# A change to a kernel

A Trainium2 kernel in raw Bass. Each change is traced through the code before it is run; then its result is given, and at the end why.

## The inputs

From the reference program:

~~~python
D_MODEL = 1024
BATCH = 1
SEQ = 256
DEPTH = 1
HEAD_DIM = 64
BLK = 128
A_GROUPS = ((128, 1), (512, 4), (2048, 16))
A_HEADS = 4
B_Q_HEADS = 8
B_KV_HEADS = 2
B_WINDOW = 128
C_HEADS = 4
N_BRANCH = 3
NUM_BUCKETS = 32
MAX_DISTANCE = max(w for w, _ in A_GROUPS)
D_FF = 4 * D_MODEL
CONV_WIDTH = 3
EPS = 1e-6
A_WIDTH = A_HEADS * HEAD_DIM
B_WIDTH = B_Q_HEADS * HEAD_DIM
C_WIDTH = C_HEADS * HEAD_DIM
B_GROUP = B_Q_HEADS // B_KV_HEADS
N_A_GROUP_HEADS = len(A_GROUPS) * A_HEADS
N_BIAS_HEADS = N_A_GROUP_HEADS + B_Q_HEADS
A_QKV_COLS = 3 * N_A_GROUP_HEADS * HEAD_DIM
B_Q_COLS = B_WIDTH
B_KV_COLS = 2 * B_KV_HEADS * HEAD_DIM
C_QKV_COLS = 3 * C_WIDTH
GATE_COLS = N_BRANCH * D_MODEL
OFF_B_Q = A_QKV_COLS
OFF_B_KV = OFF_B_Q + B_Q_COLS
OFF_C = OFF_B_KV + B_KV_COLS
OFF_GATE = OFF_C + C_QKV_COLS
IN_COLS = OFF_GATE + GATE_COLS
SCALE = HEAD_DIM ** -0.5
DEPTH_2 = 2
NA_HEADS = 8
GQA_Q_HEADS = 8
GQA_KV_HEADS = 2
GRID_W = 64
NA_WIN_ROWS = 8
NA_WIN_COLS = 16
def setup_inputs(seed=0):
    out = dict(first_inputs(seed))
    for name, value in second_inputs(seed + 1).items():
        if name != "x":
            out[name + "_2"] = value
    return out
def setup_inputs(seed=0):
    import zlib
    import numpy as np
    out = dict(_drawn_inputs(seed))
    spreads = {}
    factors = {'sinks': 4.972,
     'conv_b': 3.249,
     'norm_mix_2': 8.0,
     'gate_bias_2': 8.0,
     'qk_norm_2': 8.0,
     'na_rpb_2': 6.713,
     'swa_sink_2': 8.0,
     'norm_ffn_2': 8.0}
    for name, (base, spread) in spreads.items():
        noise = np.random.default_rng([zlib.crc32(name.encode()), seed]).standard_normal(out[name].shape)
        drawn = base * np.exp(spread * noise) if base else spread * noise
        out[name] = __import__('jax').numpy.asarray(drawn.astype(out[name].dtype))
    for name, factor in factors.items():
        out[name] = (out[name] * factor).astype(out[name].dtype)
    return out
~~~

## The kernel

This version passes the check below. Parts that the changes do not touch are left out, as marked.

~~~python
from contextlib import ExitStack, contextmanager
import numpy as np
import concourse.bass as bass
from concourse import mybir
F32 = mybir.dt.float32
F32R = mybir.dt.float32r
BF16 = mybir.dt.bfloat16
U32 = mybir.dt.uint32
ACT = mybir.ActivationFunctionType
ALU = mybir.AluOpType
AX = mybir.AxisListType
P = 128
D = 1024
S = 256
TT = S // P
KC = D // P
HD = 64
SCALE = HD ** -0.5
EPS = 1e-6
NEG = -1e30
LOWEST = -3.0e38
GC = 256
GW = KC * GC
# ... lines 24 to 26 left out
IN_QKV, IN_GATE, BR, WO = 15, 12, 4, 4
# ... lines 28 to 32 left out
G_FF = G_WO + WO
# ... lines 34 to 38 left out
LG_PQ = LG_WO + WO
# ... lines 40 to 50 left out
WO_ORDER = [(0, 0), (1, 0), (0, 1), (1, 1)] + [(g, h) for g in range(2, WO) for h in range(2)]
# ... lines 52 to 55 left out
EARLY = 2
# ... lines 57 to 74 left out
P_G1, P_G2, P_BG, P_CV, P_SK, P_POST, P_FPOST, P_END = np.cumsum(
    [0, KC, KC, 24, FF_BLOCKS * 8, B_H, D, D]).tolist()
Q_G, Q_BG, Q_SK, Q_QKN, Q_GF, Q_KEYS, Q_END = np.cumsum(
    [0, KC, 16, NQ, QKW, D, 2 * NKEY]).tolist()
# ... lines 79 to 81 left out
class Chain:
    def __init__(self, eng, sem):
        self.eng, self.sem, self.base, self.n = eng, sem, 0, 0
    def step(self, ins):
        self.n += 1
        return ins.then_inc(self.sem, 1)
    def sync(self):
        self.eng.wait_ge(self.sem, self.base + self.n)
    def link(self, ins):
        self.step(ins)
# ... lines 92 to 99 left out
        before = self.base + self.n
# ... lines 101 to 105 left out
def view(ap, *dims):
    return bass.AP(tensor=ap.tensor, offset=ap.offset, ap=[list(ap.ap[0])] + [list(d) for d in dims])
def build(nc, x_in, wstream, consts, onehot, relb, par1, par2, rpb, experts, out):
    ctx = ExitStack()
    with ctx:
        def sb(name, shape, dt=F32):
            return ctx.enter_context(nc.sbuf_tensor(name, shape, dt))
        def sem(name):
            return ctx.enter_context(nc.semaphore(name))
        X = sb("x", [P, TT, D])
        HN = sb("h_norm", [P, TT, D])
# ... lines 117 to 121 left out
        PAR = sb("params", [P, max(P_END, Q_END)])
        SMALL = sb("small", [P, 512])
# ... lines 124 to 128 left out
        ps = ctx.enter_context(nc.psum_tensor("ps", [P, 8 * 512], F32))
# ... lines 130 to 141 left out
        before = CONST[:, C_BM:C_BM + S]
# ... lines 143 to 145 left out
        PT, w0 = carve(work, w0, 16, P)
        O, w0 = carve(work, w0, TT, D)
        LG = (LG0, work[:, w0:w0 + 2056])
        MT, w0 = carve(work, w0, KC, S)
        Y, w0 = carve(work, w0, TT, D)
        GT, w0 = carve(work, w0, 24, S)
        ring = work[:, 0:RING * 2 * D].rearrange("p (r n) -> p r n", r=RING)
# ... lines 153 to 182 left out
        SC, c0 = carve(arena, c0, ROUTES, 2, NKEY)
        keys, c0 = carve(arena, c0, 2, NKEY)
        cand, c0 = carve(arena, c0, TOPK * TOPK)
        eqA, c0 = carve(arena, c0, TOPK * TOPK)
        eqB, c0 = carve(arena, c0, TOPK * TOPK)
        sv, c0 = carve(arena, c0, 2, TOPK)
        siF, c0 = carve(arena, c0, 2, TOPK)
        topv, c0 = carve(arena, c0, TOPK)
        abF, c0 = carve(arena, c0, 2, TOPK)
# ... lines 192 to 198 stand in the diff
        ga = SMALL[:, 176:176 + RING]
        gw8 = SMALL[:, 192:192 + RING]
        lbase = SMALL[:, 208:209]
        esum, ersum, topneg = SMALL[:, 216:217], SMALL[:, 217:218], SMALL[:, 218:219]
        DIAG, _ = carve(arena, c0 + 5 * TOPK, RING, P)
        junk = HN
        def bank(b, n=1):
            return ps[:, b * 512:(b + n) * 512]
        def two(t, b):
# ... lines 208 to 210 left out
        half_done = sem("half_done")
# ... lines 212 to 218 left out
        wo_taken = sem("wo_taken")
        br_taken = sem("branch_taken")
        zeroed = sem("zeroed")
        erow_ready, erow_copied, erow_stored = sem("erow_ready"), sem("erow_copied"), sem("erow_stored")
        bias_loaded = sem("bias_loaded")
        bias_turned, bias_taken = sem("bias_turned"), sem("bias_taken")
        dve_step, route_step = sem("dve_step"), sem("route_step")
        x_ready = sem("x_ready")
        low_scores, llow_scores = sem("low_scores"), sem("layer_low_scores")
        scores_ready, logits_ready, probs_ready = sem("scores_ready"), sem("logits_ready"), sem("probs_ready")
# ... lines 229 to 239 stand in the diff
        set_used = [sem(f"set_used{i}") for i in range(SETS)]
        dots_ready, gelu_ready, w_ready, diag_ready = sem("dots_ready"), sem("gelu_ready"), sem("w_ready"), sem("diag_ready")
        acc_ready = sem("acc_ready")
        pool_passed, dve_passed = sem("pool_waits_passed"), sem("dve_waits_passed")
        class Norm:
            def __init__(self, name):
                self.sq = sem(name + "_squares")
                self.var = sem(name + "_var")
                self.std = sem(name + "_std")
                self.rstd = sem(name + "_rstd")
                self.hn = sem(name + "_normed")
                self.xp = sem(name + "_transposed")
                self.hi = sem(name + "_hi")
                self.hT = sem(name + "_hT")
        n_attn, n_post, n_ffn, n_fpost = Norm("n_attn"), Norm("n_post"), Norm("n_ffn"), Norm("n_fpost")
# ... lines 255 to 281 stand in the diff
                for t in range(TT):
                    nc.vector.scalar_tensor_tensor(out=HN[:, t, :], in0=X[:, t, :], scalar=rstd[:, t:t + 1],
                                                   in1=gain_tok, op0=ALU.mult, op1=ALU.mult).then_inc(nm.hn, 1)
            if first is not None:
                split_lo(dve, first, at)
            for b in range(4):
                dve.wait_ge(nm.hi, 4 * l + b + 1)
                if gain_fm is None:
                    ins = nc.vector.tensor_tensor(two(FL, b), bank(b), two(FH, b), ALU.subtract)
                else:
                    for c in (2 * b, 2 * b + 1):
                        ins = nc.vector.scalar_tensor_tensor(out=FL[:, c, :], in0=ps[:, c * S:(c + 1) * S], scalar=gain_fm[:, c:c + 1],
                                                             in1=FH[:, c, :], op0=ALU.mult, op1=ALU.subtract)
                ins.then_inc(nm.hT, 1)
            if first is not None:
                for n in range(first + 1, first + SLOTS):
                    split_lo(dve, n, at)
        def norm_act_hi(act, nm, l, gain_fm, first=None, at=0):
            if first is not None:
                split_hi(act, first, at)
            for b in range(4):
                act.wait_ge(nm.xp, 4 * l + b + 1)
                if gain_fm is None:
                    ins = nc.scalar.activation(two(FH, b), bank(b), ACT.Copy)
                else:
                    for c in (2 * b, 2 * b + 1):
                        ins = nc.scalar.activation(FH[:, c, :], ps[:, c * S:(c + 1) * S], ACT.Copy, scale=gain_fm[:, c:c + 1])
                ins.then_inc(nm.hi, 1)
            if first is not None:
                for n in range(first + 1, first + SLOTS):
                    split_hi(act, n, at)
        def keep_warm(pe, turns, b=4):
            with pe.Fori(0, turns):
                for _ in range(4):
                    nc.tensor.matmul(bank(b), ZERO[:, 0:P], ZERO[:, :], start=True, stop=True)
        def norm_pe(pe, nm, l):
            pe.wait_ge(nm.hn, l * TT + TT)
            for b in range(4):
                for c in (2 * b, 2 * b + 1):
                    for t in range(TT):
# ... lines 322 to 337 stand in the diff
            return ps[:, t * D:(t + 1) * D]
        def split_hi(act, n, at=0):
            per = 0 if isinstance(at, int) else at.landed
            base = 0 if isinstance(at, int) else at.halves
            act.wait_ge(w_landed[n % SLOTS], per + 16 * (n // SLOTS + 1))
            if n >= SLOTS:
                act.wait_ge(half_done, base + n - SLOTS + 1)
            nc.scalar.activation(WH[:, n % SLOTS, :], W[:, n % SLOTS, :], ACT.Copy).then_inc(w_hi, 1)
        def split_lo(dve, n, at=0):
# ... lines 347 to 349 left out
        def split_pe(pe, n, at=0):
# ... lines 351 to 364 left out
        def group_fm(pe, g, b, at=0, parts=(range(KC),), also=None, done=0):
# ... lines 366 to 376 left out
        def half_tok(pe, n, b, h, at=0, also=None):
# ... lines 378 to 380 left out
            for t in range(TT):
                for c in range(h * HC, (h + 1) * HC):
                    if also and t == 0:
                        also(c)
                    ins = product(ps[:, b * 512 + t * GC:b * 512 + (t + 1) * GC], feat(c, t * P, P), cols(w, c % HC * GC, GC),
                                  False, c == KC - 1 and t == TT - 1)
            ins.then_inc(half_done, 1)
        def group_tok(pe, g, b, at=0, also=None):
# ... lines 389 to 395 left out
        class Batch:
            def __init__(self, at, fill, rows, width, q, col, kind, bias=None, sink=None):
                self.at, self.fill, self.rows, self.width, self.q, self.col = at, fill, rows, width, q, col
                self.kind, self.bias, self.sink = kind, bias, sink
                self.n = len(rows)
                self.wide = width + (sink is not None)
# ... lines 402 to 408 left out
        def scores_pe(pe, A, b, l=0):
# ... lines 410 to 412 left out
            for r, (pieces, _) in enumerate(b.rows):
# ... lines 414 to 425 left out
        def transposes_pe(pe, A, fill, sources, l, fills=None):
            for f in fills or range(-(-len(sources) // 4)):
# ... lines 428 to 430 left out
                for j, src in enumerate(sources[4 * f:4 * f + 4]):
                    ins = nc.tensor.transpose(ps[:, (4 + n % 2) * 512 + j * P:(4 + n % 2) * 512 + (j + 1) * P], src, ident)
# ... lines 433 to 442 left out
        def values_pe(pe, A, b, l=0):
# ... lines 444 to 446 left out
            for r, (_, vals) in enumerate(b.rows):
                for k, v in enumerate(vals):
                    ins = nc.tensor.matmul(out[:, r * HD:(r + 1) * HD], PT[:, r * per + k, :], v,
                                           start=k == 0, stop=k == per - 1)
            ins.then_inc(A.pTr, 1)
        def logits_dve(dve, ch, A, b, l=0):
            if b.sink is not None:
                ch.step(nc.vector.tensor_copy(b.L[:, :, b.width:], b.sink.unsqueeze(2)))
            dve.wait_ge(A.scores, l * A.batches + b.at + 1)
            src, dst, bias = b.ps, b.L[:, :, 0:b.width], b.bias
            if len(bias.shape) == 3 and bias.shape[1] != b.n:
                src = ps[:, 0:b.n * b.width].rearrange("p (n w) -> p n w", n=bias.shape[1])
                dst = LG[b.turn][:, 0:b.n * b.width].rearrange("p (n w) -> p n w", n=bias.shape[1])
            ch.link(nc.vector.scalar_tensor_tensor(out=dst, in0=src, scalar=SCALE, in1=bias,
                                                   op0=ALU.mult, op1=ALU.add))
            nc.vector.tensor_reduce(negm[b.turn][:, 0:b.n], b.L, AX.X, ALU.max, negate=True).then_inc(A.logits, 1)
        def probs_act(act, A, b, half, l=0):
            if half == 0:
                act.wait_ge(A.logits, l * A.batches + b.at + 1)
            for r in range(half * b.n // 2, (half + 1) * b.n // 2):
                ins = nc.scalar.activation(b.L[:, r, :], b.L[:, r, :], ACT.Exp, bias=negm[b.turn][:, r:r + 1],
                                           accum_out=sums[b.turn][:, r:r + 1])
            if half:
                ins.then_inc(A.probs, 1)
        def probs_dve(dve, ch, A, b, fills, l=0):
            transposed_dve(dve, A, b.fill, b.blocks, PT.rearrange("p k n -> p (k n)"), l, fills)
            if b.kind == "softmax" and fills[0] == 0:
                ch.step(nc.vector.reciprocal(rsum[b.turn][:, 0:b.n], sums[b.turn][:, 0:b.n]))
        def heads_dve(dve, ch, A, b, l=0):
            n = b.values
            dve.wait_ge(A.pTr, l * A.fills + n + 1)
            dst, src = O[:, b.q, b.col:b.col + b.n * HD], bank(4 + n % 2)[:, 0:b.n * HD]
            if b.kind == "softmax":
                ch.sync()
                nc.vector.tensor_tensor(dst.rearrange("p (n d) -> p n d", n=b.n), src.rearrange("p (n d) -> p n d", n=b.n),
                                        view(rsum[b.turn], [1, b.n], [0, HD]), ALU.mult).then_inc(A.pTt, 1)
            else:
                nc.vector.tensor_copy(dst, src).then_inc(A.pTt, 1)
# ... lines 485 to 490 left out
        def stick_dve(dve, ch, A, b):
            n, w = b.n * b.width, b.width
            prod = Y.rearrange("p t d -> p (t d)")[:, 8:8 + b.n * (w + 1)].rearrange("p (n w) -> p n w", n=b.n)
            zeros = Y.rearrange("p t d -> p (t d)")[:, 1100:1100 + w]
            ch.step(nc.vector.memset(prod[:, :, w:], 1.0))
            ch.step(nc.vector.memset(zeros, 0.0))
# ... lines 497 to 499 left out
            ch.link(nc.vector.tensor_tensor(k3, k3, view(mask, [0, b.n], [1, w]), ALU.max))
            for r in range(b.n):
                ch.step(nc.vector.tensor_tensor_scan(prod[:, r, 0:w][:, ::-1], k3[:, r, ::-1], zeros, 1.0,
                                                     ALU.mult, ALU.add))
            ch.sync()
            b3 = beta[b.turn][:, 0:n].rearrange("p (n w) -> p n w", n=b.n)
            ch.link(nc.vector.tensor_tensor(b3, b3, prod[:, :, 1:], ALU.mult))
            mask = before[:, S - w:S]
            nc.vector.tensor_tensor(b3, b3, view(mask, [0, b.n], [1, w]), ALU.mult).then_inc(A.probs, 1)
# ... lines 509 to 512 left out
        def heads_parts(eng, A, fill, l, fills):
            for f in fills:
                n = fill + f
                src = bank(6 + f if f < EARLY else 4 + n % 2)
                if eng is nc.scalar:
                    eng.wait_ge(A.pTr, l * A.fills + n + 1)
                    nc.scalar.activation(two(FH, f), src, ACT.Copy).then_inc(heads_hi, 1)
                else:
                    eng.wait_ge(heads_hi, l * 4 + (0 if isinstance(l, int) else 4) + f + 1)
                    nc.vector.tensor_tensor(two(FL, f), src, two(FH, f), ALU.subtract).then_inc(A.pTt, 1)
        def turn_heads(pe, A, fill, l, fills):
# ... lines 524 to 527 left out
            for f in fills:
                for j, src in enumerate(tiles[4 * f:4 * f + 4]):
                    ins = nc.tensor.transpose(ps[:, (6 + f) * 512 + j * P:(6 + f) * 512 + (j + 1) * P], src, ident)
                ins.then_inc(A.pTr, 1)
        def early_heads_pe(pe, A, b, taken, l=0):
            pe.wait_ge(*taken)
# ... lines 534 to 563 left out
        def merge_dve(dve, ch, A, fill, g0, n_br, gates, l=0, at=0):
# ... lines 565 to 567 left out
            def merge(g):
# ... lines 569 to 572 left out
                tmp = PT.rearrange("p k n -> p (k n)")[:, (g % 2) * 1024:(g % 2) * 1024 + (n_br - 1) * 512]
                for j in range(n_br):
                    ins = nc.vector.tensor_tensor(dst if j == 0 else tmp[:, (j - 1) * 512:j * 512], bank(b + j),
                                                  two(GT[:, KC * j:KC * (j + 1), :], g), ALU.mult)
                    if j < n_br - 1:
                        ch.step(ins)
# ... lines 579 to 581 left out
                for j in range(1, n_br):
                    ins = nc.vector.tensor_tensor(dst, dst, tmp[:, (j - 1) * 512:j * 512], ALU.add)
# ... lines 584 to 599 left out
        def wo_pe(pe, gates, g0, l=0, at=0):
            done = 0 if isinstance(l, int) else l * BR + BR
            for n, (g, h) in enumerate(WO_ORDER):
                if g < 2:
                    pe.wait_ge(*gates)
                elif h == 0:
                    pe.wait_ge(wo_taken, g - 1 if isinstance(l, int) else l * (WO - 1) + WO + g - 1)
# ... lines 607 to 618 left out
        def rows_a(heads, q):
            rows = []
            for h in heads:
                hs = [(g * A_H + h) for g in range(A_G)]
                rows.append(([(half(aqT, j // 2, j % 2, slice(q * P, (q + 1) * P)),
                               half(akT, j // 2, j % 2, slice(0, (q + 1) * P))) for j in hs],
                             [av[:, k, j * HD:(j + 1) * HD] for j in hs for k in range(q + 1)]))
            return rows
        a_blocks = biasA.rearrange("p h g w -> p (h g) w")
        add1(rows=rows_a(range(4), 0), width=3 * P, q=0, col=0, kind="softmax", bias=a_blocks[:, :, P:S])
        for h in (0, 2):
            add1(rows=rows_a((h, h + 1), 1), width=3 * S, q=1, col=h * HD, kind="softmax",
                 bias=a_blocks[:, 3 * h:3 * h + 6, :])
        for q in range(TT):
            rows = [([(half(bqT, h % 4, h // 4, slice(q * P, (q + 1) * P)),
                       bkT[HD * (h // 4):HD * (h // 4 + 1), 0:(q + 1) * P])],
                     [bv[:, k, HD * (h // 4):HD * (h // 4 + 1)] for k in range(q + 1)]) for h in range(B_H)]
            add1(rows=rows, width=(q + 1) * P, q=q, col=A_H * HD, kind="softmax",
                 bias=biasB[:, :, (1 - q) * P:S], sink=PAR[:, P_SK:P_SK + B_H])
        for q in range(TT):
            rows = [([(half(cqT, h // 2, h % 2, slice(q * P, (q + 1) * P)),
                       half(ckT, h // 2, h % 2, slice(0, (q + 1) * P)))],
                     [cv[:, k, h * HD:(h + 1) * HD] for k in range(q + 1)]) for h in range(C_H)]
            add1(rows=rows, width=(q + 1) * P, q=q, col=(A_H + B_H) * HD, kind="stick")
# ... lines 643 to 660 left out
        for kind in range(2):
            for q in range(TT):
                rows = []
                for h in range(NQ):
# ... lines 665 to 670 left out
                    rows.append(([(half(qkT, c, part, slice(q * P, (q + 1) * P)), half(qkT, k, part, slice(0, S)))], vals))
                if kind == 0:
                    bias, sink = naB[:, :, (2 - 2 * q) * GRID_W:(2 - 2 * q) * GRID_W + S], None
                else:
                    bias = view(CONST[:, C_SW + q * S:C_SW + q * S + S], [0, NQ], [1, S])
                    sink = PAR[:, Q_SK:Q_SK + NQ]
                batches2.append(Batch(len(batches2), sum(QK_FILLS) + sum(b.fills for b in batches2), rows=rows, width=S, q=q,
# ... lines 678 to 689 left out
        def _(sp):
            sp.dma_start(X[:, :, :], x_in.rearrange("(t p) d -> p t d", p=P)).then_inc(x_loaded, 16)
# ... lines 692 to 702 left out
            sp.wait_ge(x_ready, 2 * TT + 3 * LAYERS)
            sp.dma_start(out.rearrange("(t p) d -> p t d", p=P), X[:, :, :]).then_inc(out_stored, 16)
            sp.wait_ge(out_stored, 16)
        @block.gpsimd
        def _(pool):
# ... lines 708 to 717 left out
            with pool.Fori(0, LAYERS) as l:
# ... lines 719 to 721 left out
                cos = view(CONST[:, C_COS:C_COS + 1], [32, TT], [0, 10], [1, 32])
                sin = view(CONST[:, C_SIN:C_SIN + 1], [32, TT], [0, 10], [1, 32])
                r4 = [rots[j // 2][:, j % 2, :].rearrange("p (t h d) -> p t h d", t=TT, h=10) for j in range(4)]
                for j, (a, c) in enumerate(((x1, cos), (x2, sin), (x1, sin), (x2, cos))):
                    nc.gpsimd.tensor_tensor(r4[j], a, c, ALU.mult).then_inc(turned_parts, 1)
                wait_alone(pool, turned_parts, l * 4 + 4, pool_passed)
                nc.gpsimd.tensor_tensor(x1, r4[0], r4[1], ALU.subtract).then_inc(qk_ready, 1)
                nc.gpsimd.tensor_tensor(x2, r4[2], r4[3], ALU.add).then_inc(qk_ready, 1)
# ... lines 730 to 744 left out
        def _(pe):
# ... lines 746 to 822 left out
            with pe.Fori(0, LAYERS) as l:
# ... lines 824 to 856 left out
                norm_pe(pe, n_peer, l)
                def key_scores(h):
# ... lines 859 to 861 left out
                    for t in range(TT):
                        for s in range(2):
                            ins = nc.tensor.matmul(ps[:, (4 + h % 2) * 512 + (t * 2 + s) * NKEY:(4 + h % 2) * 512 + (t * 2 + s + 1) * NKEY],
                                                   pqT[:, 2 * h + s, t * P:(t + 1) * P],
                                                   PAR[:, Q_KEYS + s * NKEY:Q_KEYS + (s + 1) * NKEY], start=True, stop=True)
                    ins.then_inc(sc_done, 1)
                for j in range(L_PQ):
                    if j >= 2:
                        pe.wait_ge(lproj_taken, l * N2 + L_PROJ + L_GATE + j - 1)
                    group_fm(pe, G_LAYER + LG_PQ + j, 6 + j % 2, at, also=(
                        lambda c: c % 2 or pe.wait_ge(n_peer.hT, l * 4 + c // 2 + 1)) if j == 0 else None)
# ... lines 873 to 875 left out
                for t in range(TT):
                    for h in range(2):
                        nc.tensor.matmul(bank(2 * t + h), ZERO[:, 0:P], ZERO[:, :], start=True, stop=False)
                    with pe.Fori(0, PH * PASSES) as i:
                        use = l * USES + i + t * PH * PASSES
                        for q in range(SETS):
                            pe.wait_ge(diag_ready, use * SETS + q + 1)
                            for r in range(q * SET, (q + 1) * SET):
                                for h in range(2):
                                    ins = nc.tensor.matmul(bank(2 * t + h), DIAG[:, r, :], ring[:, r, D + h * 512:D + (h + 1) * 512],
# ... lines 886 to 891 left out
        def _(act):
            act.dma_start(relb_sb[0:NB_BUCKETS + 1, :], relb).then_inc(bias_in, 16)
            act.dma_start(ohot[0:NB_BUCKETS + 1, :], onehot).then_inc(bias_in, 16)
            act.dma_start(PAR[:, 0:P_CV], par1[:, 0:P_CV]).then_inc(gains1_loaded, 16)
            act.dma_start(PAR[:, P_CV:P_END], par1[:, P_CV:P_END]).then_inc(par1_loaded, 16)
            act.wait_ge(x_loaded, 16)
            norm_act(act, n_attn, stream, 0, rows=True)
# ... lines 899 to 905 left out
            norm_act_hi(act, n_attn, 0, PAR[:, P_G1:P_G1 + KC], first=0)
# ... lines 907 to 913 left out
            def take1(g):
                act.wait_ge(half_done, 2 * g + 2)
                src = bank(6 + g % 2)
                t2 = src.rearrange("p (t n) -> p t n", t=TT)
# ... lines 918 to 921 left out
                elif g < 9:
                    ins = nc.scalar.activation(av[:, :, (g - 6) * GC:(g - 5) * GC], t2, ACT.Copy)
                elif g < 11:
                    ins = nc.scalar.activation(bqT[:, 2 * (g - 9):2 * (g - 8), :], t2, ACT.Copy)
                elif g == 11:
                    nc.scalar.activation(bkT, src[:, 0:S], ACT.Copy)
                    ins = nc.scalar.activation(bv, src[:, S:2 * S].rearrange("p (t n) -> p t n", t=TT), ACT.Copy)
                elif g < 15:
                    ins = nc.scalar.activation((cqT, ckT, cv)[g - 12], t2, ACT.Copy)
                else:
                    for j in range(2):
                        f = 2 * (g - G_GATE) + j
                        ins = nc.scalar.activation(GT[:, f, :], t2[:, j, :], ACT.Identity, bias=PAR[:, P_BG + f:P_BG + f + 1])
                ins.then_inc(proj_taken, 1)
            def gates_act(count, taken):
                act.wait_ge(*taken)
# ... lines 938 to 950 left out
                elif what[0] == "S":
                    for b, half in due:
                        probs_act(act, AT1, b, half)
                    due = []
                    stick_act(act, AT1, what[1])
                elif what[0] == "O":
                    heads_parts(nc.scalar, AT1, what[1].fill + what[1].copies, 0, range(EARLY))
            gates_act(3 * KC, (proj_taken, IN_QKV + IN_GATE))
            merge_act(act, AT1, fill_o1, G_BR)
# ... lines 960 to 967 stand in the diff
                act.wait_ge(half_done, done)
                for gv in range(2):
                    ins = nc.scalar.activation(ffacc[:, j, gv, :], bank(6 + j)[:, gv * S:(gv + 1) * S], ACT.Identity,
                                               scale=cvw(gv, 2), bias=cvw(gv, 3))
                ins.then_inc(ff_init, 1)
            def ff_gelu_act(blk, j):
                act.wait_ge(ff_conv, blk + 1)
                nc.scalar.activation(ffacc[:, j, 0, :], ffacc[:, j, 0, :], ACT.Gelu_apprx_tanh).then_inc(ff_gelu, 1)
            def static_taps(n):
                return lambda gv, k: PAR[:, P_CV + n * 8 + gv * 4 + k:P_CV + n * 8 + gv * 4 + k + 1]
# ... lines 978 to 985 left out
            with act.Fori(0, FF_BLOCKS // 2 - 1) as i:
                at = At(i, F_BODY)
                split_hi(act, F_HALF + 6, at)
                for j in range(2):
                    def taps(gv, k):
                        return PAR[:, bass.ds(i * 16 + (P_CV + 16 + j * 8 + gv * 4 + k), 1)]
                    split_hi(act, F_HALF + 7 + 2 * j, at)
                    act.wait_ge(ff_prod, i * 2 + j + 1)
                    ff_init_act(j, taps, at.halves + F_HALF + 6 + 2 * j)
                    split_hi(act, F_HALF + 8 + 2 * j, at)
                    ff_gelu_act(i * 2 + 2 + j, j)
# ... lines 997 to 1003 stand in the diff
                def load():
                    act.dma_start(PAR[:, 0:Q_SK], par2[l, :, 0:Q_SK]).then_inc(gains2_loaded, 16)
                    act.dma_start(PAR[:, Q_SK:Q_END], par2[l, :, Q_SK:Q_END]).then_inc(par2_loaded, 16)
                    act.dma_start(naB, na_rows[l]).then_inc(na_loaded, 16)
                root_table(302)
                norm_act(act, n_mix, stream, l, ready=l * 3 + TT, between=load, rows=True)
                act.wait_ge(gains2_loaded, l * 16 + 16)
                norm_act_hi(act, n_mix, l, PAR[:, Q_G:Q_G + KC], first=L_HALF, at=at)
                def take2(g):
                    act.wait_ge(half_done, at.halves + L_HALF + 2 * g + 2)
                    t2 = bank(6 + g % 2).rearrange("p (t n) -> p t n", t=TT)
                    if g < 6:
                        ins = nc.scalar.activation(QK[:, :, g * GC:(g + 1) * GC], t2, ACT.Copy)
                    elif g == 6:
                        nc.scalar.activation(QK[:, :, 6 * GC:6 * GC + P], t2[:, :, 0:P], ACT.Copy)
                        ins = nc.scalar.activation(vb, t2[:, :, P:2 * P], ACT.Copy)
                    elif g < 9:
                        ins = nc.scalar.activation(va[:, :, (g - 7) * GC:(g - 6) * GC], t2, ACT.Copy)
                    else:
                        for j in range(2):
                            f = 2 * (g - L_PROJ) + j
                            ins = nc.scalar.activation(GT[:, f, :], t2[:, j, :], ACT.Identity, bias=PAR[:, Q_BG + f:Q_BG + f + 1])
                    ins.then_inc(lproj_taken, 1)
                    for part, last in enumerate((3, 6)):
                        h0, h1 = QK_PARTS[part]
                        if g == last:
                            act.wait_ge(lproj_taken, l * N2 + last + 1)
                            nc.scalar.activation(qksq[part], QK[:, :, h0 * HD:h1 * HD], ACT.Square).then_inc(qksq_ready, 1)
# ... lines 1032 to 1039 left out
                            probs_act(act, AT2, *due.pop(0), l)
                        split_hi(act, L_HALF + 2 * g + 1 + SLOTS, at)
                        take2(g)
                        g += 1
                    elif what[0] == "S":
                        due += [(what[1], 0), (what[1], 1)]
                    elif what[0] == "O":
                        heads_parts(nc.scalar, AT2, what[1].fill + what[1].copies, l, range(EARLY))
                gates_act(2 * KC, (lproj_taken, l * N2 + L_PROJ + L_GATE))
                merge_act(act, AT2, fill_o2, G_LAYER + LG_BR, l, at)
# ... lines 1050 to 1057 stand in the diff
                    nc.scalar.activation(topv, topv, ACT.Exp, bias=topneg, accum_out=esum).then_inc(texp_ready, 1)
                def take_scores(h):
                    act.wait_ge(sc_done, l * PH + h + 1)
                    nc.scalar.activation(SC[:, 0:STEPS, :, :].rearrange("p (t h) s n -> p t h (s n)", h=PH)[:, :, h, :],
                                         bank(4 + h % 2).rearrange("p (t n) -> p t n", t=TT), ACT.Copy).then_inc(sc_ready, 1)
                for j in range(L_PQ):
                    n = 2 * (LG_PQ + j) + SLOTS
                    if n < L_HALVES:
                        split_hi(act, L_HALF + n, at)
# ... lines 1067 to 1096 left out
        def _(dve):
            ch = Chain(dve, dve_step)
            dve.wait_ge(x_loaded, 16)
            norm_dve_pre(dve, n_attn, 0, PAR[:, P_G1:P_G1 + KC], None, first=0)
# ... lines 1101 to 1129 left out
                elif what[0] == "P":
                    pass
                elif what[1].kind == "softmax":
                    logits_dve(dve, ch, AT1, what[1])
                else:
                    stick = what[1]
            merge_dve(dve, ch, AT1, fill_o1, G_BR, 3, (gates_on, 1))
            for g in range(WO):
                for n in range(2 * (G_WO + g) + SLOTS, 2 * (G_WO + g) + SLOTS + 2):
# ... lines 1139 to 1146 stand in the diff
                dve.wait_ge(ff_init, blk + 1)
                for back, k in ((1, 1), (2, 0)):
                    for gv in range(2):
                        acc = ffacc[:, j, gv, back:S]
                        ins = nc.vector.scalar_tensor_tensor(out=acc, in0=bank(6 + j)[:, gv * S:(gv + 1) * S - back], scalar=taps(gv, k),
                                                             in1=acc, op0=ALU.mult, op1=ALU.add)
                        if back == 1:
                            ch.step(ins)
                    if back == 1:
                        ch.sync()
                ins.then_inc(ff_conv, 1)
            def ff_gate_dve(blk, j):
                dve.wait_ge(ff_gelu, blk + 1)
                nc.vector.tensor_tensor(ffp[:, j, :], ffacc[:, j, 0, :], ffacc[:, j, 1, :], ALU.mult).then_inc(ff_prod, 1)
# ... lines 1161 to 1165 left out
            def static_taps(n):
                return lambda gv, k: PAR[:, P_CV + n * 8 + gv * 4 + k:P_CV + n * 8 + gv * 4 + k + 1]
# ... lines 1168 to 1176 left out
            with ch.loop(FF_BLOCKS // 2 - 1, 4) as i:
                at = At(i, F_BODY)
                split_lo(dve, F_HALF + 6, at)
                for j in range(2):
                    def taps(gv, k):
                        return PAR[:, bass.ds(i * 16 + (P_CV + 16 + j * 8 + gv * 4 + k), 1)]
                    split_lo(dve, F_HALF + 7 + 2 * j, at)
                    ff_conv_dve(i * 2 + 2 + j, j, taps)
                    split_lo(dve, F_HALF + 8 + 2 * j, at)
                    ff_gate_dve(i * 2 + 2 + j, j)
                split_lo(dve, F_HALF + 11, at)
                for j in range(2):
# ... lines 1189 to 1195 stand in the diff
                dve.wait_ge(x_ready, l * 3 + 2 * TT)
                at = At(l, L_HALVES)
                norm_dve_pre(dve, n_mix, l, PAR[:, Q_G:Q_G + KC], None, first=L_HALF, at=at)
                dve.wait_ge(par2_loaded, l * 16 + 16)
                dve.wait_ge(na_loaded, l * 16 + 16)
                na4 = naB.rearrange("p h (k n) -> p (h k) n", k=NA_KK)
                ch.step(nc.vector.tensor_tensor(na4, na4, view(CONST[:, C_NA:C_NA + GRID_W], [0, NQ * NA_KK], [1, GRID_W]), ALU.add))
                def los(g):
                    for n in range(2 * g + SLOTS, min(2 * g + SLOTS + 2, L_HALVES)):
                        split_lo(dve, L_HALF + n, at)
                def heads_var(part):
                    dve.wait_ge(qksq_ready, l * 2 + part + 1)
                    ch.link(nc.vector.tensor_reduce(hssq[part], qksq[part].rearrange("p t (h d) -> p (t h) d", d=HD), AX.X, ALU.add))
                    nc.vector.tensor_scalar(hssq[part], hssq[part], 1.0 / HD, EPS, ALU.mult, ALU.add).then_inc(qkvar_ready, 1)
                def heads_normed(part):
# ... lines 1211 to 1216 left out
                    ch.link(nc.vector.tensor_tensor(qk4, qk4, view(hrstd[part], [n, TT], [1, n], [0, HD]), ALU.mult))
                    return nc.vector.tensor_tensor(qk, qk, view(PAR[:, Q_QKN + h0 * HD:Q_QKN + h1 * HD], [0, TT], [1, n * HD]), ALU.mult)
# ... lines 1219 to 1243 left out
                    elif what[0] == "O":
                        heads_parts(nc.vector, AT2, what[1].fill + what[1].copies, l, range(EARLY))
                    elif what[0] == "V":
                        heads_dve(dve, ch, AT2, what[1], l)
                merge_dve(dve, ch, AT2, fill_o2, G_LAYER + LG_BR, 2, (gates_on, l + 2), l, at)
                for g in range(WO):
                    los(LG_WO + g)
                    dve.wait_ge(half_done, at.halves + L_HALF + 2 * LG_WO + wo_done(g))
                    dst = X[:, :, g * GC:(g + 1) * GC]
# ... lines 1253 to 1259 stand in the diff
                        rc.link(nc.vector.max(best[:, 0:8], vals))
                        rc.link(nc.vector.max_index(where[:, 0:8], best[:, 0:8], vals))
                        rc.link(nc.vector.match_replace(vals, best[:, 0:8], vals, LOWEST))
                        rc.link(nc.vector.max(best[:, 8:16], vals))
                        rc.step(nc.vector.max_index(where[:, 8:16], best[:, 8:16], vals))
                    def first_keys():
                        rc.link(nc.vector.tensor_copy(keys, SC[:, bass.ds(k, 1), :, :].rearrange("p a s n -> p (a s) n")))
                        top16(keys[:, 0, :], sv[:, 0, :], si[:, 0, :])
                    def second_keys():
                        top16(keys[:, 1, :], sv[:, 1, :], si[:, 1, :])
                    def pairs():
                        rc.sync()
                        rc.step(nc.vector.tensor_copy(siF, si))
                        rc.link(nc.vector.tensor_tensor(cand.rearrange("p (a b) -> p a b", a=TOPK), view(sv[:, 0, :], [1, TOPK], [0, TOPK]),
                                                        view(sv[:, 1, :], [0, TOPK], [1, TOPK]), ALU.add))
                        top16(cand, topv, sel[:, 0, :])
                        nc.vector.tensor_scalar(topneg, topv[:, 0:1], -1.0, None, ALU.mult).then_inc(topd_ready, 1)
                    def indices():
                        rc.sync()
                        rc.step(nc.vector.tensor_scalar(sel[:, 1, :], sel[:, 0, :], 4, None, ALU.logical_shift_right))
# ... lines 1280 to 1282 left out
                        for j, eq, eq3 in both:
                            rc.step(nc.vector.tensor_tensor(eq3, view(abF[:, j, :], [1, TOPK], [0, TOPK]), view(iota16, [0, TOPK], [1, TOPK]), ALU.is_equal))
                        rc.sync()
                        for j, eq, eq3 in both:
                            rc.step(nc.vector.tensor_tensor(eq3, eq3, view(siF[:, j, :], [0, TOPK], [1, TOPK]), ALU.mult))
                        rc.sync()
                        for j, eq, eq3 in both:
                            rc.step(nc.vector.tensor_reduce(eF[:, j, :], eq3, AX.X, ALU.add))
                        rc.sync()
                        rc.link(nc.vector.scalar_tensor_tensor(out=eF[:, 0, :], in0=eF[:, 0, :], scalar=float(NKEY), in1=eF[:, 1, :],
                                                               op0=ALU.mult, op1=ALU.add))
                        nc.vector.tensor_scalar(EIDX[:, b, :], eF[:, 0, :], lbase, None, ALU.add).then_inc(routed, 1)
                    def gates():
                        dve.wait_ge(texp_ready, l * ROUTES + k + 1)
                        rc.link(nc.vector.reciprocal(ersum, esum))
                        nc.vector.tensor_scalar(GWT[:, b, :], topv, ersum, None, ALU.mult).then_inc(gates_ready, 1)
                        rc.restart()
                    return first_keys, second_keys, pairs, indices, gates
                ch.step(nc.vector.memset(SC[:, STEPS, :, :], 0.0))
# ... lines 1302 to 1309 left out
                for t in range(TT):
                    with dve.Fori(0, PH // 2) as i:
                        for b in range(2):
                            k = i * 2 + (t * PH + b)
                            for c in range(PASSES):
                                use = l * USES + i * (2 * PASSES) + (t * PH * PASSES + b * PASSES + c)
                                def dots(q):
                                    for r in range(q * SET, (q + 1) * SET):
                                        dve.wait_ge(g_landed[r], use * 16 + 16)
                                        ins = nc.vector.tensor_tensor_reduce(ring[:, r, 0:D], HN[:, t, :], ring[:, r, 0:D], 1.0, 0.0,
                                                                             ALU.mult, ALU.add, hd[:, r:r + 1])
                                    ins.then_inc(dots_ready, 1)
                                def weights(q):
                                    dve.wait_ge(gelu_ready, use * SETS + q + 1)
                                    nc.vector.tensor_tensor(gw8[:, q * SET:(q + 1) * SET], ga[:, q * SET:(q + 1) * SET],
                                                            GWT[:, b, c * RING + q * SET:c * RING + (q + 1) * SET], ALU.mult).then_inc(w_ready, 1)
# ... lines 1326 to 1339 left out
                for t in range(TT):
                    dve.wait_ge(acc_ready, l * TT + t + 1)
                    nc.vector.tensor_tensor(X[:, t, :], X[:, t, :], ps[:, 2 * t * 512:(2 * t + 2) * 512], ALU.add).then_inc(x_ready, 1)
                ch.sync()
                nc.vector.tensor_scalar(lbase, lbase, float(EXPERTS), None, ALU.add).then_inc(dve_step, 1)
# ... lines 1345 to 1351 left out
def shape_constants():
# ... lines 1353 to 1374 left out
    for v, (step, limit) in enumerate(((1, 128), (4, 512), (16, 2048), (1, 127))):
        for x in range(EW):
            dist = S - 1 - x
            ok = 0 <= dist <= limit and dist % step == 0
            oh[int(t5_bucket(np.array(dist))) if ok else NB_BUCKETS, v, x] = 1
    return c, oh.reshape(NB_BUCKETS + 1, VAR * EW)
def pack(w, tok=()):
    n = w.shape[1] // GC
    w = w.reshape(KC, P, n, GC)
    by_features = w.reshape(KC, P, n, 2, P).transpose(2, 3, 1, 0, 4).reshape(n, 2, P, HW)
    by_chunks = w.reshape(2, HC, P, n, GC).transpose(3, 0, 2, 1, 4).reshape(n, 2, P, HW)
# ... lines 1386 to 1390 left out
def lay_out(i):
# ... lines 1392 to 1394 left out
    bq = w[:, 2304:2816].reshape(D, 8, HD)[:, pairs].reshape(D, 512)
    w = cat([w[:, :2304], bq, w[:, 2816:]], 1)
    groups = [pack(w, TOK_1), pack(cat([i["w_br_a"][0], i["w_br_b"][0], i["w_br_c"][0]], 0)), pack(i["w_out"][0], range(WO))[WO_HALVES]]
    up = pack(i["w_up"][0].reshape(D, 2, FF_BLOCKS, P).transpose(0, 2, 1, 3).reshape(D, 2 * FF_BLOCKS * P))
    dn = i["w_down"][0].reshape(FF_BLOCKS, P, D)
# ... lines 1400 to 1404 left out
    for l in range(LAYERS):
        w = i["w_in_2"][l]
        qb = w[:, 1536:2048].reshape(D, 8, HD)[:, pairs].reshape(D, 512)
        w = cat([w[:, 0:1024], qb, w[:, 2048:2304], w[:, 1024:1536], w[:, 2304:]], 1)
        groups += [pack(w, range(L_PROJ)), pack(cat([i["w_branch_na_2"][l], i["w_branch_swa_2"][l]], 0)), pack(i["w_out_2"][l], range(WO))[WO_HALVES],
# ... lines 1410 to 1423 left out
    return {
# ... lines 1425 to 1427 left out
        "experts": cat([i["peer_down_2"].reshape(-1, D), i["peer_up_2"].reshape(-1, D)], 1),
    }
def kernel(**inputs):
# ... lines 1431 to 1438 left out
    result = nc.dram_tensor("result", (S, D), F32, kind="ExternalOutput").ap()
    build(nc, *args, result)
    return run(nc, [arrays], core_ids=[0]).results[0]["result"].reshape(1, S, D)
~~~

## The check

Each version is built for the chip and then run in the instruction-level simulator with its race detector on. The run must end, and the outputs must be finite and agree with the reference within bounds. A version can fail by a data race, a semaphore race, a deadlock, NaN or inf, wrong values, a read of memory that it has not written, or a refusal by the build. The simulator fills memory that was never written with NaN and refuses most reads of bytes that still belong to an earlier tile.

## Change 1, to the kernel above

~~~diff
--- before.py
+++ after.py
@@ -192,7 +192,7 @@
         eF, c0 = carve(arena, c0, 2, TOPK)
         si = arena[:, c0:c0 + 2 * TOPK].bitcast(U32).rearrange("p (a k) -> p a k", k=TOPK)
         sel = arena[:, c0 + 2 * TOPK:c0 + 5 * TOPK].bitcast(U32).rearrange("p (a k) -> p a k", k=TOPK)
-        ssq, std, rstd = SMALL[:, 0:2], SMALL[:, 2:4], SMALL[:, 4:6]
+        ssq, std, rstd, ssq_early = SMALL[:, 0:2], SMALL[:, 2:4], SMALL[:, 4:6], SMALL[:, 6:8]
         negm, sums, rsum = ([SMALL[:, at + 8 * turn:at + 8 * turn + 8] for turn in range(2)] for at in (224, 240, 256))
         hssq, hrstd = ([SMALL[:, at + TT * h0:at + TT * h1] for h0, h1 in QK_PARTS] for at in (32, 96))
         hd = SMALL[:, 160:160 + RING]
@@ -229,11 +229,13 @@
         pT_ready, pT_taken = sem("pT_ready"), sem("pT_taken")
         lscores_ready, llogits_ready, lprobs_ready = sem("layer_scores_ready"), sem("layer_logits_ready"), sem("layer_probs_ready")
         lpT_ready, lpT_taken = sem("layer_pT_ready"), sem("layer_pT_taken")
+        ff_squared, ff_gained = sem("ff_squared"), sem("ff_gained")
         ff_init, ff_conv, ff_gelu, ff_gated = sem("ff_init"), sem("ff_conv"), sem("ff_gelu"), sem("ff_gated")
         out_stored = sem("out_stored")
         gains1_loaded, gains2_loaded, par2_loaded, na_loaded, na_stored = sem("gains1_loaded"), sem("gains2_loaded"), sem("par2_loaded"), sem("na_loaded"), sem("na_stored")
         qk_normed, turned_parts = sem("qk_normed"), sem("turned_parts")
         qksq_ready, qkvar_ready, qkstd_ready, qk_ready = sem("qksq_ready"), sem("qkvar_ready"), sem("qkstd_ready"), sem("qk_ready")
+        sq_early, var_early = sem("squares_early"), sem("variance_early")
         sc_done, sc_ready = sem("sc_done"), sem("sc_ready")
         topd_ready, texp_ready, routed, gates_ready = sem("topd_ready"), sem("texp_ready"), sem("routed"), sem("gates_ready")
         g_landed = [sem(f"g_landed{i}") for i in range(RING)]
@@ -255,27 +257,42 @@
         n_mix, n_peer = Norm("n_mix"), Norm("n_peer")
         def root_table(col):
             nc.scalar.activation(SMALL[:, col:col + 1], ident[:, 0:1], ACT.Sqrt)
-        def norm_act(act, nm, src, l, ready=None, between=None, rows=False):
+        EARLY_D = (WO - 1) * GC
+        def squares_act(act, src, taken):
+            act.wait_ge(*taken)
             for t in range(TT):
+                nc.scalar.activation(junk[:, t, 0:EARLY_D], src(t)[:, 0:EARLY_D], ACT.Square,
+                                     accum_out=ssq_early[:, t:t + 1]).then_inc(sq_early, 1)
+        def norm_act(act, nm, src, l, ready=None, between=None, rows=False, first=0, one=None):
+            for t in range(TT):
+                if t and between:
+                    between()
                 if ready is not None:
                     act.wait_ge(x_ready, ready + t + 1)
-                if t and between:
-                    between()
-                ins = nc.scalar.activation(junk[:, t, :], src(t), ACT.Square, accum_out=ssq[:, t:t + 1])
+                ins = nc.scalar.activation(junk[:, t, first:], src(t)[:, first:], ACT.Square, accum_out=ssq[:, t:t + 1])
+                if one and t == 0:
+                    ins.then_inc(one, 1)
             ins.then_inc(nm.sq, 1)
             act.wait_ge(nm.var, l + 1)
             nc.scalar.activation(std, ssq, ACT.Sqrt).then_inc(nm.std, 1)
             if rows:
                 act.wait_ge(nm.rstd, l + 1)
                 nc.scalar.activation(HN[:, 1, :], X[:, 1, :], ACT.Copy, scale=rstd[:, 1:2]).then_inc(nm.hn, 1)
-        def norm_dve_rstd(dve, nm, l):
+        def norm_dve_rstd(dve, nm, l, split=None):
+            if split is not None:
+                dve.wait_ge(sq_early, split)
+                nc.vector.tensor_scalar(ssq_early, ssq_early, 1.0 / D, EPS, ALU.mult, ALU.add).then_inc(var_early, TT)
+                dve.wait_ge(var_early, split)
             dve.wait_ge(nm.sq, l + 1)
-            nc.vector.tensor_scalar(ssq, ssq, 1.0 / D, EPS, ALU.mult, ALU.add).then_inc(nm.var, 1)
+            if split is not None:
+                nc.vector.scalar_tensor_tensor(out=ssq, in0=ssq, scalar=1.0 / D, in1=ssq_early, op0=ALU.mult, op1=ALU.add).then_inc(nm.var, 1)
+            else:
+                nc.vector.tensor_scalar(ssq, ssq, 1.0 / D, EPS, ALU.mult, ALU.add).then_inc(nm.var, 1)
             dve.wait_ge(nm.std, l + 1)
             nc.vector.reciprocal(rstd, std).then_inc(nm.rstd, 1)
             dve.wait_ge(nm.rstd, l + 1)
-        def norm_dve_pre(dve, nm, l, gain_fm, gain_tok, first=None, at=0):
-            norm_dve_rstd(dve, nm, l)
+        def norm_dve_pre(dve, nm, l, gain_fm, gain_tok, first=None, at=0, split=None):
+            norm_dve_rstd(dve, nm, l, split)
             if gain_tok is None:
                 nc.vector.tensor_scalar(HN[:, 0, :], X[:, 0, :], rstd[:, 0:1], None, ALU.mult).then_inc(nm.hn, 1)
             else:
@@ -322,16 +339,15 @@
                         ins = nc.tensor.transpose(ps[:, c * S + t * P:c * S + (t + 1) * P],
                                                   HN[:, t, c * P:(c + 1) * P], ident)
                 ins.then_inc(nm.xp, 1)
-        def norm_dve_post(dve, ch, nm, gain, src):
-            norm_dve_rstd(dve, nm, 0)
-            for t in range(TT):
-                ch.step(nc.vector.scalar_tensor_tensor(out=Y[:, t, :], in0=src(t), scalar=rstd[:, t:t + 1],
-                                                       in1=gain, op0=ALU.mult, op1=ALU.mult))
+        def norm_dve_post(dve, ch, nm, gained, split=None):
+            norm_dve_rstd(dve, nm, 0, split)
             ch.sync()
             for t in range(TT):
-                nc.vector.tensor_tensor(X[:, t, :], X[:, t, :], Y[:, t, :], ALU.add).then_inc(x_ready, 1)
+                nc.vector.scalar_tensor_tensor(out=X[:, t, :], in0=gained[:, t, :], scalar=rstd[:, t:t + 1], in1=X[:, t, :],
+                                               op0=ALU.mult, op1=ALU.add).then_inc(x_ready, 1)
         def stream(t):
             return X[:, t, :]
+        YG = PT.rearrange("p k n -> p (k n)")[:, 0:TT * D].rearrange("p (t d) -> p t d", t=TT)
         def unnormed(t):
             return Y[:, t, :]
         def ff_result(t):
@@ -960,8 +976,9 @@
             for n in range(2 * G_WO, 2 * (G_WO + WO)):
                 split_hi(act, n + SLOTS)
             root_table(300)
+            squares_act(act, unnormed, (wo_taken, WO - 1))
             act.wait_ge(wo_taken, WO)
-            norm_act(act, n_post, unnormed, 0)
+            norm_act(act, n_post, unnormed, 0, first=EARLY_D)
             norm_act(act, n_ffn, stream, 0, ready=0, rows=True)
             norm_act_hi(act, n_ffn, 0, PAR[:, P_G2:P_G2 + KC])
             def ff_init_act(j, cvw, done):
@@ -997,7 +1014,7 @@
                 split_hi(act, F_HALF + 11, at)
             root_table(301)
             act.wait_ge(half_done, L_HALF)
-            norm_act(act, n_fpost, ff_result, 0)
+            norm_act(act, n_fpost, ff_result, 0, between=lambda: act.wait_ge(ff_gained, 1), one=ff_squared)
             act.wait_ge(na_stored, LAYERS * 2 * NQ * 16)
             with act.Fori(0, LAYERS) as l:
                 at = At(l, L_HALVES)
@@ -1050,8 +1067,9 @@
                 for n in range(2 * LG_WO, 2 * LG_PQ):
                     split_hi(act, L_HALF + n + SLOTS, at)
                 root_table(303)
+                squares_act(act, stream, (wo_taken, l * (WO - 1) + WO + WO - 1))
                 act.wait_ge(x_ready, l * 3 + 2 * TT + 1)
-                norm_act(act, n_peer, stream, l)
+                norm_act(act, n_peer, stream, l, first=EARLY_D)
                 norm_act_hi(act, n_peer, l, None)
                 def gate_exp(k):
                     act.wait_ge(topd_ready, l * ROUTES + k + 1)
@@ -1139,8 +1157,10 @@
                     split_lo(dve, n)
                 dve.wait_ge(half_done, 2 * G_WO + wo_done(g))
                 nc.vector.tensor_copy(Y[:, :, g * GC:(g + 1) * GC], bank(6 + g % 2).rearrange("p (t n) -> p t n", t=TT)).then_inc(wo_taken, 1)
-            dve.wait_ge(wo_taken, WO)
-            norm_dve_post(dve, ch, n_post, PAR[:, P_POST:P_POST + D], unnormed)
+                dve.wait_ge(wo_taken, g + 1)
+                ch.step(nc.vector.tensor_tensor(YG[:, :, g * GC:(g + 1) * GC], Y[:, :, g * GC:(g + 1) * GC],
+                                                view(PAR[:, P_POST + g * GC:P_POST + (g + 1) * GC], [0, TT], [1, GC]), ALU.mult))
+            norm_dve_post(dve, ch, n_post, YG, split=TT)
             dve.wait_ge(x_ready, TT)
             norm_dve_pre(dve, n_ffn, 0, PAR[:, P_G2:P_G2 + KC], None)
             def ff_conv_dve(blk, j, taps):
@@ -1189,7 +1209,11 @@
                     dve.wait_ge(half_done, at.halves + F_HALF + 9 + j)
                     ff_parts_dve(i * 2 + 2 + j, j)
             dve.wait_ge(half_done, L_HALF)
-            norm_dve_post(dve, ch, n_fpost, PAR[:, P_FPOST:P_FPOST + D], ff_result)
+            nc.vector.tensor_tensor(Y[:, 1, :], ff_result(1), PAR[:, P_FPOST:P_FPOST + D], ALU.mult).then_inc(ff_gained, 1)
+            dve.wait_ge(ff_squared, 1)
+            ch.step(nc.vector.tensor_tensor(Y[:, 0, :], ff_result(0), PAR[:, P_FPOST:P_FPOST + D], ALU.mult))
+            dve.wait_ge(ff_gained, 1)
+            norm_dve_post(dve, ch, n_fpost, Y)
             dve.wait_ge(zeroed, 1)
             ch.restart()
             with dve.Fori(0, LAYERS) as l:
@@ -1253,7 +1277,7 @@
                     ins = nc.vector.tensor_tensor(dst, dst, bank(6 + g % 2).rearrange("p (t n) -> p t n", t=TT), ALU.add)
                     ins.then_inc(wo_taken if g < WO - 1 else x_ready, 1)
                 dve.wait_ge(x_ready, l * 3 + 2 * TT + 1)
-                norm_dve_pre(dve, n_peer, l, None, PAR[:, Q_GF:Q_GF + D])
+                norm_dve_pre(dve, n_peer, l, None, PAR[:, Q_GF:Q_GF + D], split=l * TT + 2 * TT)
                 def route(k, b):
                     rc = Chain(dve, route_step)
                     def top16(vals, best, where):
~~~

### Trace

**1. The diff, hunk by hunk.**
- `ssq_early` = SMALL cols 6:8.
- New semaphores `ff_squared`, `ff_gained`, `sq_early`, `var_early`.
- `squares_act` squares columns 0:768 into `junk` (HN), accumulating into `ssq_early`. `norm_act` gains `first` and `one`, and calls `between()` before the `x_ready` wait. `norm_dve_rstd` gains `split`.
- `norm_dve_post` now computes X = gained*rstd + X. `YG` is a view of PT.
- ACT: early squares before n_post and n_peer; n_fpost gets the wait on `ff_gained` and the signal `ff_squared`.
- DVE: YG products inside the first Wo loop; n_fpost products in Y, alternating PSUM banks; n_peer gets `split=l * TT + 2 * TT`.

**2. Widths and space.** EARLY_D = 3*256 = 768. SMALL cols 6:8 sit between `rstd` (4:6) and `hssq` (from 32). The other printed slices begin at 160, 176, 192, 208, 216, 224, 240, 256 and 300 to 303. Lines 193 to 198 print no other use of 6:8. No SBUF is added. YG needs 2*1024 = 2048 floats, and PT is 16*128 = 2048, so it fits exactly.

**3. Counts of `sq_early`.** Each `squares_act` gives two increments of 1. n_post: the count reaches 2 and the wait is `split=TT` = 2. Layer 0: it reaches 4, wait 0+4. Layer l: 2+2(l+1) = 2l+4, equal to the wait. `var_early` receives TT from one instruction, so it has 2, then 4, then 2l+4, the same thresholds. The Trainium skill describes compute semaphores as incremented by 1; is a step of 2 legal? Nothing printed refuses it, and no skill line states such a builder check. A small doubt stays open.

**4. Early squares at n_post.** ACT waits `wo_taken` >= 3. DVE's copies g = 0, 1, 2 each add one, so Y columns 0:768 are written. The g = 3 copy writes 768:1024, which ACT does not read before `act.wait_ge(wo_taken, WO)`. DVE's YG products only read Y. HN as scratch: its last printed reader is the n_attn transposes, and ACT waited for `nm.xp` in `norm_act_hi`. Ordered.

**5. Early squares at n_peer.** `wo_taken` is 4 after the first stage and grows by 3 per layer, since g = 3 signals `x_ready`. The wait is 3l+7: for l=0 it is 7, for l=1 it is 10, exactly after g = 2. X columns 0:768 are final by then, and DVE's g = 3 add touches 768:1024. The remaining squares follow `x_ready` 3l+5, which is that add.

**6. Arithmetic of the split.** `ssq_early` becomes early/D + EPS. DVE waits `var_early`, then `nm.sq`, and forms ssq/D + ssq_early: EPS counted once, all 1024 columns counted once. The in-place update and the STT that reads it are separated by a semaphore wait, which the DVE needs for a same-engine read-after-write. Next layer's ACT overwrite of `ssq_early` comes after ACT's own `act.wait_ge(nm.var, l + 1)`, signalled by that reading STT. For n_peer, DVE writes HN only after `sq_early` and `nm.sq`, so the scratch writes are finished.

**7. YG in PT.** Could PT still be in use? The P·V matmuls read PT and signal `A.pTr`, on which DVE waits in `heads_dve`. `merge_dve` uses PT as `tmp`, written and read only by DVE; the reading adds precede YG, and `dve.wait_ge(wo_taken, g + 1)`, on a copy that DVE issues after those adds, covers them. The sync at lines 579 to 581 is left out. Within the new loop, `dve.wait_ge(wo_taken, g + 1)` covers each Y slice before its product. The shapes are [P,2,256] on all three operands, the gain through a step of 0. P_POST lies in the DMA that brings P_SK; DVE has used P_SK for sinks by then. `ch.sync()` covers all four YG steps before the X update.

**8. Removed waits.** `dve.wait_ge(wo_taken, WO)` is reproduced at g=3 by `g + 1` = 4. The old STT into Y is gone; X is now written directly. `x_ready` still gets TT increments per post norm, so 2, 4, and later 3l+4 hold.

**9. n_fpost banks.** `ff_result(0)` is banks 0-1, `ff_result(1)` banks 2-3. ACT squares t=0 while DVE multiplies t=1. ACT's `between` waits `ff_gained` before banks 2-3; DVE waits `ff_squared` before banks 0-1. No two engines share a bank. No cycle either: each first access needs only `half_done` >= L_HALF. Both STT inputs of the X update are SBUF, starting at partition 0. Y[:,1,:] is fenced by `dve.wait_ge(ff_gained, 1)` and Y[:,0,:] by `ch.sync()`.

**10. Y written earlier than before.** The products start at `half_done` >= L_HALF instead of after the std. Any FF operand of the PE sharing that region has been read by then, and ACT's gelu outputs were taken by DVE through `ff_gelu`. ACT's n_fpost touches only PSUM, HN and SMALL.

**11. The moved `between()`.** For n_mix, `load` now issues its three DMAs after `x_ready` >= 3l+3 rather than 3l+4. At l=0 that means the first X update is done and the second may be running. Does the second read PAR? It reads Y, rstd and X only; both readers of P_FPOST finished before the first update (`ff_gained` and `ch.sync()`). PAR is clear.
For l=1 the threshold is 6: X[:,0] is updated, while DVE may still wait for `acc_ready` of t=1 and the PE may be reading DIAG and ring. PAR's readers (Q_GF by DVE, Q_KEYS by PE before `sc_done`, which ACT waited on) are past.

**12. naB in the same load.** Would its DMA hit Y, ring or DIAG? The declaration of naB is left out. Its indexing shows 8 rows of 384 = 3072 floats, the same as biasA's 4*3*256 = 3072, which would suit a shared bias buffer, though this is not shown. Only an alias with `work` (Y, ring) or the DIAG part of the arena would race; no printed line shows one.

**13. Other neighbours.** `ff_squared` is attached to the t=0 square, `nm.sq` to the t=1 square, so no instruction takes both. `n_ffn` with `ready=0` and no `between` behaves as before. `ch.restart()` after n_fpost still follows a sync covering every step.

**14. Weighing.** No printed line leads to a fault. The riskiest access is the earlier `load`: for PAR it is closed by `ch.sync()` before the STT that increments `x_ready`; for naB it rests on an unseen placement. The increment of 2 is a lesser doubt. The forecast is that the version passes.

Verdict before the run: it passes the check (chance of passing: 79 in 100).

### Result

The version passed the check.

## Why change 1 passed

A near version failed with a data race:

~~~text
PsumBankConflict: PSUM bank conflict (core 0): Activation READ(ps) and the earlier DVE READ(ps) both use PSUM bank 0, partitions 0-31, and nothing orders them: the earlier instruction is DVE instruction #524 and engine Activation is only synchronized with DVE instructions through #523.
Prior Instruction I-7227 : DVE TensorTensor wait:S[half_done]>=166 out=[dt.float32@work_set+8200:[[16392, 128], [1, 1024]]] in=[dt.float32@ps_set:[[4096, 128], [1, 1024]], dt.float32@params_set+1328:[[2976, 128], [1, 1024]]] op=AluOpType.mult  update:S[dve_step]++1
[cut]
~~~

From that version to this one:

~~~diff
--- before.py
+++ after.py
@@ -230,4 +230,5 @@
         lscores_ready, llogits_ready, lprobs_ready = sem("layer_scores_ready"), sem("layer_logits_ready"), sem("layer_probs_ready")
         lpT_ready, lpT_taken = sem("layer_pT_ready"), sem("layer_pT_taken")
+        ff_squared, ff_gained = sem("ff_squared"), sem("ff_gained")
         ff_init, ff_conv, ff_gelu, ff_gated = sem("ff_init"), sem("ff_conv"), sem("ff_gelu"), sem("ff_gated")
         out_stored = sem("out_stored")
@@ -263,5 +264,5 @@
                 nc.scalar.activation(junk[:, t, 0:EARLY_D], src(t)[:, 0:EARLY_D], ACT.Square,
                                      accum_out=ssq_early[:, t:t + 1]).then_inc(sq_early, 1)
-        def norm_act(act, nm, src, l, ready=None, between=None, rows=False, first=0):
+        def norm_act(act, nm, src, l, ready=None, between=None, rows=False, first=0, one=None):
             for t in range(TT):
                 if t and between:
@@ -270,4 +271,6 @@
                     act.wait_ge(x_ready, ready + t + 1)
                 ins = nc.scalar.activation(junk[:, t, first:], src(t)[:, first:], ACT.Square, accum_out=ssq[:, t:t + 1])
+                if one and t == 0:
+                    ins.then_inc(one, 1)
             ins.then_inc(nm.sq, 1)
             act.wait_ge(nm.var, l + 1)
@@ -1012,5 +1015,5 @@
             root_table(301)
             act.wait_ge(half_done, L_HALF)
-            norm_act(act, n_fpost, ff_result, 0)
+            norm_act(act, n_fpost, ff_result, 0, between=lambda: act.wait_ge(ff_gained, 1), one=ff_squared)
             act.wait_ge(na_stored, LAYERS * 2 * NQ * 16)
             with act.Fori(0, LAYERS) as l:
@@ -1207,6 +1210,8 @@
                     ff_parts_dve(i * 2 + 2 + j, j)
             dve.wait_ge(half_done, L_HALF)
-            for t in range(TT):
-                ch.step(nc.vector.tensor_tensor(Y[:, t, :], ff_result(t), PAR[:, P_FPOST:P_FPOST + D], ALU.mult))
+            nc.vector.tensor_tensor(Y[:, 1, :], ff_result(1), PAR[:, P_FPOST:P_FPOST + D], ALU.mult).then_inc(ff_gained, 1)
+            dve.wait_ge(ff_squared, 1)
+            ch.step(nc.vector.tensor_tensor(Y[:, 0, :], ff_result(0), PAR[:, P_FPOST:P_FPOST + D], ALU.mult))
+            dve.wait_ge(ff_gained, 1)
             norm_dve_post(dve, ch, n_fpost, Y)
             dve.wait_ge(zeroed, 1)
~~~

The easiest place to break is n_fpost. DVE now multiplies `ff_result` by the gain while ACT squares the same PSUM result, and both start on `half_done` at `L_HALF`.

`ff_result(0)` is banks 0-1 and `ff_result(1)` is banks 2-3. DVE takes t=1 first while ACT squares t=0. ACT's `between` waits for `ff_gained` before t=1, and `dve.wait_ge(ff_squared, 1)` holds DVE's t=0 product until ACT's t=0 square is done. Neither engine needs the other for its first access, so no cycle forms.

The near version ran both products in t order with no such wait. Its message names the DVE TensorTensor that reads `ps_set` from offset 0, 1024 wide, waits for `half_done` >= 166 and increments `dve_step`: the t=0 product. The Activation read is cut from the text; it is likely the t=0 square.

The rule stands in the message and in the Trainium skill's PSUM page: two engines may not be in one bank and quadrant unordered, read against read included. In the kernel before the change, DVE read the result only after `nm.std`, hence after both squares. The chip was not run.

The trace in hindsight. The forecast was right. Step 9 decided it: disjoint banks first, then `ff_gained` and `ff_squared` before the swap, with the cycle ruled out. A slip, in step 2: "The other printed slices begin at 160, 176" leaves out `hrstd`, which begins at 96, and others, such as `ersum` at 217; columns 6:8 stay clear all the same. The other counts recompute, 2l+4, 3l+7 and 3l+5 among them.

Step 3's doubt is settled for the build and the checker: the increment by `TT` is accepted. Step 12's doubt about an early `naB` load gave no reported race; its placement is left out. Step 10's statement on FF operands, and step 7's on the sync in lines 579 to 581, also rested on unseen lines.

To carry over. When a change moves a PSUM read ahead of the wait that kept it behind another engine's read of the same result, list the banks of each half for both engines and find a wait for every shared bank, reads against reads included. Then check that the two new waits form no cycle.
